# A change to a kernel

A Trainium2 kernel in Tile for eight cores. Each change is traced through the code before it is run; then its result is given, and at the end why.

## The inputs

From the reference program:

~~~python
D_MODEL = 2048
BATCH = 1
SEQ = 256
DEPTH = 1
N_HEADS_A = 16
D_LAT = 256
D_HEAD_A = 128
D_ATTN = N_HEADS_A * D_HEAD_A
N_HEADS_IDX = 16
D_IDX = 64
TOPK_MAX = 256
Q_BLOCK = 128
D_RNN = 2048
N_BLK_RNN = 16
D_BLK_RNN = D_RNN // N_BLK_RNN
CONV_W = 4
LRU_C = 8.0
N_BUCKETS = 32
MAX_DIST = 128
ALPHA = (2 * DEPTH) ** 0.25
BETA = (8 * DEPTH) ** -0.25
LN_EPS = 1e-5
IN_SIZES = (N_HEADS_A * D_LAT, D_LAT, D_ATTN, N_HEADS_IDX * D_IDX, D_IDX, N_HEADS_IDX,
            D_RNN, D_RNN, D_MODEL, D_MODEL)
D_IN = sum(IN_SIZES)
SPLIT_POINTS = tuple(int(v) for v in np.cumsum(IN_SIZES)[:-1])
kernel_name = "hybrid_dsa_rglru_gated_deepnorm"
_drawn_inputs = setup_float32
def setup_float32(seed: int = 0) -> dict:
    key = jax.random.key(0)
    ks = jax.random.split(key, 18)
    f32 = jnp.float32
    nrm = lambda k, shape, s: jax.random.normal(k, shape, f32) * s
    u = jax.random.uniform(ks[9], (DEPTH, D_RNN), f32, 0.9, 0.999)
    p = u ** (1.0 / LRU_C)
    lru_lambda = jnp.log(p) - jnp.log1p(-p)
    return {
        "x": jax.random.normal(ks[0], (BATCH, SEQ, D_MODEL), f32),
        "w_in": nrm(ks[1], (DEPTH, D_MODEL, D_IN), D_MODEL ** -0.5),
        "kv_norm_g": 1.0 + nrm(ks[2], (DEPTH, D_LAT), 0.02),
        "w_uv": nrm(ks[3], (DEPTH, N_HEADS_A, D_LAT, D_HEAD_A), D_LAT ** -0.5),
        "w_branch_a": nrm(ks[4], (DEPTH, D_ATTN, D_MODEL), BETA * D_ATTN ** -0.5),
        "conv_w": nrm(ks[5], (DEPTH, CONV_W, D_RNN), CONV_W ** -0.5),
        "conv_b": nrm(ks[6], (DEPTH, D_RNN), 0.02),
        "w_gate_a": nrm(ks[7], (DEPTH, N_BLK_RNN, D_BLK_RNN, D_BLK_RNN), D_BLK_RNN ** -0.5),
        "b_gate_a": nrm(ks[8], (DEPTH, D_RNN), 0.02),
        "w_gate_x": nrm(ks[10], (DEPTH, N_BLK_RNN, D_BLK_RNN, D_BLK_RNN), D_BLK_RNN ** -0.5),
        "b_gate_x": nrm(ks[11], (DEPTH, D_RNN), 0.02),
        "lru_lambda": lru_lambda,
        "w_branch_b": nrm(ks[12], (DEPTH, D_RNN, D_MODEL), BETA * D_RNN ** -0.5),
        "rel_bias": nrm(ks[13], (N_BUCKETS, N_HEADS_A), 0.5),
        "w_out": nrm(ks[14], (DEPTH, D_MODEL, D_MODEL), BETA * D_MODEL ** -0.5),
        "ln_g": 1.0 + nrm(ks[15], (DEPTH, D_MODEL), 0.02),
        "ln_b": nrm(ks[16], (DEPTH, D_MODEL), 0.02),
    }
def setup_float32(seed=0):
    import zlib
    import numpy as np
    out = dict(_drawn_inputs(seed))
    spreads = {}
    factors = {'kv_norm_g': 8.0,
     'conv_b': 59.504,
     'w_gate_a': 32.112,
     'b_gate_a': 64.0,
     'b_gate_x': 64.0,
     'lru_lambda': 29.464,
     'rel_bias': 6.067,
     'ln_g': 7.535,
     'ln_b': 7.967,
     'w_gate_x': 8.0}
    for name, (base, spread) in spreads.items():
        noise = np.random.default_rng([zlib.crc32(name.encode()), seed]).standard_normal(out[name].shape)
        drawn = base * np.exp(spread * noise) if base else spread * noise
        out[name] = __import__('jax').numpy.asarray(drawn.astype(out[name].dtype))
    for name, factor in factors.items():
        out[name] = (out[name] * factor).astype(out[name].dtype)
    return out
def setup_inputs():
    return {k: jnp.asarray(v).astype(jnp.bfloat16) for k, v in setup_float32(0).items()}
~~~

## The kernel

This version passes the check below. Lines that stand in the diff are not repeated here, as marked.

~~~python
import math
import numpy as np
import ml_dtypes
import concourse.bass as bass
from concourse import mybir
BF = mybir.dt.bfloat16
F32 = mybir.dt.float32
AF = mybir.ActivationFunctionType
OP = mybir.AluOpType
X = mybir.AxisListType.X
EIGHT = ("core_a", "core_b", "hbm")
GROUPS = [list(range(8))]
ALPHA = 2 ** 0.25
EPS = 1e-5
BIG = -1.0e30
TAKEN = -(2.0 ** 127)
Q_LAT, C_KV, A_GATE, Q_IDX, K_IDX, W_IDX, X_RNN, R_GATE, G_A, G_B = (
    0, 4096, 4352, 6400, 7424, 7488, 7504, 9552, 11600, 13648)
def input_shard_spec():
    return {
        "w_uv": (None, EIGHT, None, None),
        "w_branch_a": (None, None, EIGHT),
        "w_branch_b": (None, None, EIGHT),
        "w_out": (None, None, EIGHT),
        "conv_w": (None, None, EIGHT),
        "conv_b": (None, EIGHT),
        "w_gate_a": (None, EIGHT, None, None),
        "b_gate_a": (None, EIGHT),
        "w_gate_x": (None, EIGHT, None, None),
# ... lines 30 to 35 stand in the diff
    nf = np.maximum(n, 1).astype(np.float32)
    large = 16 + (np.log(nf / np.float32(16)) / np.float32(math.log(128 / 16)) * np.float32(16)).astype(np.int32)
    large = np.minimum(large, 31)
    return np.where(n < 16, n, large)
def _tables():
    bf = ml_dtypes.bfloat16
    hot = np.zeros((33, 512), np.float32)
    dist = 255 - np.arange(512)
    b = _bucket(dist)
    for m in range(512):
        if dist[m] >= 0:
            hot[b[m], m] = 16.0
        else:
            hot[32, m] = BIG
    causal = np.zeros((8, 32, 256), np.float32)
    keys = np.arange(256)
    for c in range(8):
        for i in range(32):
            q = (i // 16) * 128 + 16 * c + i % 16
            causal[c, i, keys > q] = BIG
    sel = np.zeros((128, 48), np.float32)
    for p in range(128):
        sel[p, p % 32] = 1.0
# ... lines 59 to 65 stand in the diff
    hot_np, causal_np, sel_np = _tables()
    hot_d = nc.inline_tensor(hot_np, name="hot_table")
    causal_d = nc.inline_tensor(causal_np, name="causal_table")
    sel_d = nc.inline_tensor(sel_np, name="sel_table")
    toep_d = nc.dram_tensor("toep_scratch", [2, 512], BF)
    pid = nc.sync.partition_id()
    with (
        tc.sbuf_pool(name="sb", bufs=1) as sb,
        tc.psum_pool(name="ptp", bufs=2) as ptp,
        tc.psum_pool(name="pmm", bufs=4) as pmm,
# ... lines 76 to 187 stand in the diff
            nc.vector.tensor_copy(prT[:], tpp[:])
# ... lines 189 to 280 stand in the diff
            la = sb.tile([128, 2, 256], F32, name="la")
# ... lines 282 to 401 stand in the diff
~~~

## The check

Each version is built for the chip and then run in the instruction-level simulator with its race detector on. The run must end, and the outputs must be finite and agree with the reference within bounds. A version can fail by a data race, a semaphore race, a deadlock, NaN or inf, wrong values, a read of memory that it has not written, or a refusal by the build. The simulator fills memory that was never written with NaN and refuses most reads of bytes that still belong to an earlier tile. Tile gives a tile its slot at its first write; tiles of one tag take their slots in the order in which the code first writes them, while other ready work may be reordered; a deadlock over slots is found when the kernel is built.

## Change 1, to the kernel above

~~~diff
--- before.py
+++ after.py
@@ -30,6 +30,8 @@
         "b_gate_x": (None, EIGHT),
         "lru_lambda": (None, EIGHT),
         "rel_bias": (None, EIGHT),
+        "ln_g": (None, EIGHT),
+        "ln_b": (None, EIGHT),
     }
 def _bucket(dist):
     n = np.maximum(dist, 0)
@@ -59,7 +61,7 @@
     for half in range(2):
         for par in range(2):
             for r in range(4):
-                sel[2 * (4 * half + r) + par, 32 + half * 8 + par * 4 + r] = 1.0
+                sel[64 + 2 * (4 * half + r) + par, 32 + half * 8 + par * 4 + r] = 1.0
     return hot.astype(bf), causal.reshape(256, 256).astype(bf), sel.astype(bf)
 def kernel(tc, ins, outs):
     nc = tc.nc
@@ -76,112 +78,136 @@
         tc.psum_pool(name="plg", bufs=2) as plg,
     ):
         cT = sb.tile([128, 2, 256], F32, name="cT")
-        kT = sb.tile([128, 256], F32, name="kT")
-        wq = sb.tile([16, 32], F32, name="wq")
-        Q = sb.tile([128, 8, 32], F32, name="Q")
+        kw = sb.tile([80, 256], F32, name="kw")
+        wq = sb.tile([80, 32], F32, name="wq")
+        Q = sb.tile([64, 2, 8, 32], F32, name="Q")
         M = sb.tile([128, 2, 256], BF, name="M")
         H = sb.tile([128, 8, 2, 256], BF, name="H")
         A = [sb.tile([128, 8, 2, 128], BF, name=f"A{i}") for i in range(2)]
         G = [sb.tile([128, 8, 2, 128], BF, name=f"G{i}") for i in range(2)]
-        Y = [sb.tile([128, 8, 134], mybir.dt.int32, name=f"Y{i}") for i in range(2)]
-        shared = [cT, kT, wq, Q, M, H, *A, *G, *Y]
-        with tc.collective(replica_groups=GROUPS, shared_outs=[t[:] for t in shared], sems=10) as cc:
-            s_e1, s_q, s_m, s_h, s_a0, s_a1, s_g0, s_g1, s_y0, s_y1 = cc.sems
-            s_a, s_g, s_y = (s_a0, s_a1), (s_g0, s_g1), (s_y0, s_y1)
+        S = [sb.tile([128, 8, 6], F32, name=f"S{i}") for i in range(2)]
+        Y = [sb.tile([128, 8, 256], BF, name=f"Y{i}") for i in range(2)]
+        shared = [cT, kw, wq, Q, M, H, *A, *G, *S, *Y]
+        with (
+            tc.collective(replica_groups=GROUPS, shared_outs=[t[:] for t in shared], sems=12) as cc,
+            tc.manual_schedule(),
+        ):
+            s_e1, s_q, s_m, s_h, s_a0, s_a1, s_g0, s_g1, s_s0, s_s1, s_y0, s_y1 = cc.sems
+            s_a, s_g, s_s, s_y = (s_a0, s_a1), (s_g0, s_g1), (s_s0, s_s1), (s_y0, s_y1)
             w = ins["w_in"][0].rearrange("(k p) c -> p k c", p=128)
             xd = ins["x"][0].rearrange("(b p) d -> p b d", p=128)
+            queue = []
+            def cols(start, n, per=None):
+                return w[:, :, bass.ds(pid * (per or n) + start, n)]
+            def bulk(name, src, n=256, tag=None, parts=2):
+                box = []
+                k = 16 // parts
+                def part(i):
+                    if not box:
+                        box.append(sb.tile([128, 16, n], BF, name=name, tag=tag or name))
+                    return nc.sync.dma_start(out=box[0][:, i * k:(i + 1) * k, :], in_=src[:, i * k:(i + 1) * k, :])
+                queue.extend((part, i) for i in range(parts))
+                return box
+            def pump(n, inst=None):
+                for _ in range(n):
+                    if queue:
+                        f, i = queue.pop(0)
+                        dma = f(i)
+                        if inst is not None:
+                            tc.add_manual_dep(dma.ins, inst.ins.name, mybir.DependencyInfo(mybir.DependencyClass.Sync, mybir.DependencyReason.DATA), reason="paced load")
             x_sb = [sb.tile([128, 2, 512], BF, name=f"x{c}") for c in range(4)]
-            for c in range(4):
+            def load_x(c):
                 nc.sync.dma_start(out=x_sb[c][:], in_=xd[:, :, c * 512:(c + 1) * 512])
-            def load(name, start, n, per=None):
-                t = sb.tile([128, 16, n], BF, name=name)
-                nc.sync.dma_start(out=t[:], in_=w[:, :, bass.ds(pid * (per or n) + start, n)])
-                return t
+            w_xr = bulk("w_xr", cols(X_RNN, 256))
+            w_qi = bulk("w_qi", cols(Q_IDX, 128), 128, parts=1)
+            w_ql = [bulk(f"w_ql{h}", cols(Q_LAT + h * 256, 256, per=512)) for h in range(2)]
+            w_rg = bulk("w_rg", cols(R_GATE, 256))
+            w_ag = bulk("w_ag", cols(A_GATE, 256))
+            w_gb = bulk("w_gb", cols(G_B, 256))
+            w_ga = bulk("w_ga", cols(G_A, 256))
+            wB = bulk("w_bb", ins["w_branch_b"][0].rearrange("(k p) c -> p k c", p=128), tag="w_xr")
+            wA = bulk("w_ba", ins["w_branch_a"][0].rearrange("(k p) c -> p k c", p=128))
+            wO = bulk("w_o", ins["w_out"][0].rearrange("(k p) c -> p k c", p=128), tag="w_ql0")
+            xs = sb.tile([128, 2, 256], BF, name="xs")
+            queue.append((lambda i: nc.sync.dma_start(out=xs[:], in_=xd[:, :, bass.ds(pid * 256, 256)]), 0))
+            lngb = sb.tile([128, 2, 256], BF, name="lngb")
+            for i, n in enumerate(("ln_g", "ln_b")):
+                queue.append((lambda i, n=n: nc.sync.dma_start(out=lngb[:, i], in_=ins[n][0:1, :].to_broadcast([128, 256])), i))
+            load_x(0)
+            load_x(1)
+            pump(1)
+            load_x(2)
+            load_x(3)
+            pump(1)
             ws = sb.tile([128, 16, 42], BF, name="ws")
-            nc.sync.dma_start(out=ws[:, :, 0:16], in_=w[:, :, bass.ds(pid * 16 + C_KV, 16)])
-            nc.sync.dma_start(out=ws[:, :, 16:32], in_=w[:, :, bass.ds(pid * 16 + C_KV + 128, 16)])
-            nc.sync.dma_start(out=ws[:, :, 32:40], in_=w[:, :, bass.ds(pid * 8 + K_IDX, 8)])
-            nc.sync.dma_start(out=ws[:, :, 40:42], in_=w[:, :, bass.ds(pid * 2 + W_IDX, 2)])
-            w_qi = load("w_qi", Q_IDX, 128)
+            nc.sync.dma_start(out=ws[:, :, 0:32], in_=cols(C_KV, 32))
+            nc.sync.dma_start(out=ws[:, :, 32:42], in_=cols(K_IDX, 10))
+            pump(1)
+            pr = sb.tile([18, 128], BF, name="pr")
+            nc.sync.dma_start(out=pr[0:8], in_=ins["conv_w"][0].rearrange("k (b p) -> (k b) p", p=128))
+            for i, n in enumerate(("conv_b", "b_gate_a", "b_gate_x", "lru_lambda")):
+                nc.sync.dma_start(out=pr[8 + 2 * i:10 + 2 * i], in_=ins[n][0].rearrange("(b p) -> b p", p=128))
+            for u in range(2):
+                nc.sync.dma_start(out=pr[16 + u:17 + u].rearrange("o (r p) -> o r p", p=16),
+                                  in_=ins["kv_norm_g"].rearrange("o (r u p) -> u o r p", u=2, p=16)[u])
+            wga = sb.tile([128, 2, 128], BF, name="wga")
+            nc.sync.dma_start(out=wga[:], in_=ins["w_gate_a"][0].rearrange("n d e -> d n e"))
+            wgx = sb.tile([128, 2, 128], BF, name="wgx")
+            nc.sync.dma_start(out=wgx[:], in_=ins["w_gate_x"][0].rearrange("n d e -> d n e"))
+            sel = sb.tile([128, 48], BF, name="sel")
+            nc.sync.dma_start(out=sel[:], in_=sel_d[:, :])
             causal = sb.tile([32, 256], BF, name="causal")
             nc.sync.dma_start(out=causal[:], in_=causal_d[bass.ds(pid * 32, 32), :])
-            w_xr = load("w_xr", X_RNN, 256)
-            pr = sb.tile([18, 128], BF, name="pr")
-            nc.scalar.dma_start(out=pr[0:8], in_=ins["conv_w"][0].rearrange("k (b p) -> (k b) p", p=128))
-            for i, n in enumerate(("conv_b", "b_gate_a", "b_gate_x", "lru_lambda", "kv_norm_g")):
-                nc.scalar.dma_start(out=pr[8 + 2 * i:10 + 2 * i], in_=ins[n][0].rearrange("(b p) -> b p", p=128))
-            sel = sb.tile([128, 48], BF, name="sel")
-            nc.scalar.dma_start(out=sel[:], in_=sel_d[:, :])
             hot = sb.tile([33, 512], BF, name="hot")
-            nc.scalar.dma_start(out=hot[:], in_=hot_d[:, :])
+            nc.sync.dma_start(out=hot[:], in_=hot_d[:, :])
             rb = sb.tile([33, 2], BF, name="rb")
-            nc.gpsimd.memset(rb[:], 1.0)
-            nc.scalar.dma_start(out=rb[0:32], in_=ins["rel_bias"][:, :])
-            wga = sb.tile([128, 2, 128], BF, name="wga")
-            nc.scalar.dma_start(out=wga[:], in_=ins["w_gate_a"][0].rearrange("n d e -> d n e"))
-            wgx = sb.tile([128, 2, 128], BF, name="wgx")
-            nc.scalar.dma_start(out=wgx[:], in_=ins["w_gate_x"][0].rearrange("n d e -> d n e"))
-            w_ql = [load(f"w_ql{h}", Q_LAT + h * 256, 256, per=512) for h in range(2)]
-            w_rg = load("w_rg", R_GATE, 256)
-            wuv = sb.tile([128, 2, 2, 128], BF, name="wuv")
-            for h in range(2):
-                nc.sync.dma_start(out=wuv[:, :, h, :], in_=ins["w_uv"][0, h].rearrange("(u p) e -> p u e", p=128))
-            w_ag = load("w_ag", A_GATE, 256)
-            w_ga = load("w_ga", G_A, 256)
-            w_gb = load("w_gb", G_B, 256)
-            big = {}
-            for n in ("w_branch_b", "w_branch_a", "w_out"):
-                big[n] = sb.tile([128, 16, 256], BF, name=n, tag={"w_out": "w_ql1", "w_branch_b": "w_xr"}.get(n, n))
-                nc.sync.dma_start(out=big[n][:], in_=ins[n][0].rearrange("(k p) c -> p k c", p=128))
-            xs = sb.tile([128, 2, 256], BF, name="xs")
-            nc.sync.dma_start(out=xs[:], in_=xd[:, :, bass.ds(pid * 256, 256)])
-            lngb = sb.tile([128, 2, 2048], BF, name="lngb", tag="w_ql0")
-            lng, lnb = lngb[:, 0], lngb[:, 1]
-            nc.sync.dma_start(out=lng, in_=ins["ln_g"][0:1, :].to_broadcast([128, 2048]))
-            nc.sync.dma_start(out=lnb, in_=ins["ln_b"][0:1, :].to_broadcast([128, 2048]))
             ident = sb.tile([128, 128], BF, name="ident")
             nc.gpsimd.memset(ident[:], 1.0)
             nc.gpsimd.affine_select(out=ident[:], in_=ident[:], pattern=[[-1, 128]], compare_op=OP.is_equal,
                                     fill=0.0, base=0, channel_multiplier=1)
+            nc.gpsimd.memset(rb[:], 1.0)
+            nc.sync.dma_start(out=rb[0:32], in_=ins["rel_bias"][:, :])
+            pump(2)
             flip = sb.tile([128, 128], BF, name="flip")
             nc.gpsimd.memset(flip[:], 1.0)
             nc.gpsimd.affine_select(out=flip[:], in_=flip[:], pattern=[[1, 128]], compare_op=OP.is_equal,
                                     fill=0.0, base=-127, channel_multiplier=1)
-            pw = sb.tile([128, 2], F32, name="pw")
-            nc.gpsimd.memset(pw[:, 0:1], 0.5)
-            nc.gpsimd.memset(pw[:, 1:2], -0.5)
+            pw = sb.tile([128, 1], F32, name="pw")
+            nc.gpsimd.memset(pw[:], -0.5)
             ones32 = sb.tile([128, 128], F32, name="ones32")
             nc.gpsimd.memset(ones32[:], 1.0)
+            xp = sb.tile([128, 2, 260], F32, name="xp")
+            nc.gpsimd.memset(xp[:, :, 0:3], 0.0)
             sel32 = sb.tile([128, 32], F32, name="sel32")
             nc.gpsimd.tensor_copy(sel32[:], sel[:, 0:32])
             xT = sb.tile([128, 16, 256], BF, name="xT")
+            psx = [pmm.tile([128, 256], F32, name="mm") for _ in range(2)]
             for c in range(4):
                 tp = ptp.tile([128, 4, 256], BF, name="tp")
                 for kk in range(4):
                     for b in range(2):
                         nc.tensor.transpose(tp[:, kk, b * 128:(b + 1) * 128], x_sb[c][:, b, kk * 128:(kk + 1) * 128], ident[:])
-                if c % 2 == 0:
-                    nc.vector.tensor_copy(xT[:, 4 * c:4 * c + 4, :], tp[:])
-                else:
-                    nc.scalar.copy(xT[:, 4 * c:4 * c + 4, :], tp[:])
-            def proj(wt, c0, m=128):
+                nc.vector.tensor_copy(xT[:, 4 * c:4 * c + 2, :], tp[:, 0:2])
+                nc.scalar.copy(xT[:, 4 * c + 2:4 * c + 4, :], tp[:, 2:4])
+                if c % 2:
+                    for j in range(2):
+                        for k in range(4 * c - 4, 4 * c + 4):
+                            nc.tensor.matmul(psx[j][:], lhsT=w_xr[0][:, k, j * 128:(j + 1) * 128], rhs=xT[:, k, :], start=(k == 0), stop=(k == 15))
+            def proj(lhsT, m=128, n=1, n2=0, mid=None):
                 ps = pmm.tile([128, 256], F32, name="mm")
                 for k in range(16):
-                    nc.tensor.matmul(ps[:m], lhsT=wt[:, k, c0:c0 + m], rhs=xT[:, k, :], start=(k == 0), stop=(k == 15))
+                    inst = nc.tensor.matmul(ps[:m], lhsT=lhsT(k), rhs=xT[:, k, :], start=(k == 0), stop=(k == 15))
+                    if k == 0:
+                        pump(n, inst)
+                    if k == 7:
+                        pump(n2, inst)
+                        if mid:
+                            mid()
                 return ps
-            ps = proj(ws, 0, 42)
-            sh = sb.tile([42, 256], F32, name="sh")
-            nc.vector.tensor_copy(sh[:], ps[:42])
-            inc = cc.remote_dma_broadcast_einops(cT[:], sh[0:32], remote_sem=s_e1, repeat="R (u p) f -> S (R p) u f", sizes=dict(u=2))
-            inc += cc.remote_dma_broadcast_einops(kT[0:64], sh[32:40], remote_sem=s_e1, repeat="R p f -> S (R p) f")
-            inc += cc.remote_dma_broadcast_einops(kT[64:128], sh[32:40], remote_sem=s_e1, repeat="R p f -> S (R p) f")
-            inc += cc.remote_dma_broadcast_einops(wq[:], sh[40:42], remote_sem=s_e1, rearrange="R p (b S q) -> S (R p) (b q)", sizes=dict(b=2, S=8))
-            cc.wait_inc(s_e1, inc, acquire=[cT[:], kT[:], wq[:]])
-            ps = proj(w_qi, 0)
-            qi = sb.tile([128, 256], F32, name="qi")
-            nc.vector.tensor_copy(qi[:], ps[:])
-            inc = cc.remote_dma_broadcast_einops(Q[:], qi[:], remote_sem=s_q, rearrange="R p (b S q) -> S p R (b q)", sizes=dict(b=2, S=8))
-            cc.wait_inc(s_q, inc, acquire=[Q[:]])
+            def half(box, j):
+                return lambda k: box[0][:, k, j * 128:(j + 1) * 128]
+            for j in range(2):
+                nc.scalar.copy(xp[:, j, 3:259], psx[j][:])
             tpp = ptp.tile([128, 18], BF, name="tp")
             nc.tensor.transpose(tpp[:], pr[:], ident[0:18, 0:18])
             prT = sb.tile([128, 18], F32, name="prT")
@@ -189,92 +215,51 @@
             hb = sb.tile([128, 4], F32, name="hb")
             nc.vector.tensor_scalar(hb[:], prT[:, 10:14], 0.5, None, OP.mult)
             sp4 = sb.tile([128, 2], F32, name="sp4")
-            nc.scalar.activation(sp4[:], prT[:, 14:16], AF.Softplus, scale=-1.0)
-            nc.vector.tensor_scalar(sp4[:], sp4[:], 4.0, None, OP.mult)
-            psb = plg.tile([128, 512], F32, name="lg")
-            nc.tensor.matmul(psb[0:2], lhsT=rb[:], rhs=hot[:], start=True, stop=True)
-            fb = sb.tile([2, 512], BF, name="fb")
-            nc.scalar.copy(fb[:], psb[0:2])
-            nc.scalar.dma_start(out=toep_d[:, :], in_=fb[:])
-            T = sb.tile([128, 2, 256], BF, name="T")
-            src = toep_d[:, :]
-            src = bass.AP(tensor=src.tensor, offset=0, ap=[[1, 128], [512, 2], [1, 256]])
-            Tr = sb.tile([128, 2, 256], BF, name="Tr")
-            nc.scalar.dma_start(out=Tr[:], in_=src)
-            psb = plg.tile([128, 2, 256], F32, name="lg")
-            nc.tensor.matmul(psb[:].rearrange("p h j -> p (h j)"), lhsT=flip[:], rhs=Tr[:].rearrange("p h j -> p (h j)"), start=True, stop=True)
-            nc.scalar.copy(T[:], psb[:])
-            xp = sb.tile([128, 2, 260], F32, name="xp")
-            nc.gpsimd.memset(xp[:, :, 0:3], 0.0)
+            ps = proj(lambda k: ws[:, k, :], 42, n=0)
+            sh = sb.tile([42, 256], F32, name="sh")
+            nc.vector.tensor_copy(sh[:], ps[:42])
+            inc = cc.remote_dma_broadcast_einops(cT[:], sh[0:32], remote_sem=s_e1, repeat="R (u p) f -> S (R p) u f", sizes=dict(u=2))
+            inc += cc.remote_dma_broadcast_einops(kw[:], sh[32:42], remote_sem=s_e1, repeat="R p f -> S (R p) f")
+            inc += cc.remote_dma_broadcast_einops(wq[:], sh[32:42], remote_sem=s_e1, rearrange="R p (b S q) -> S (R p) (b q)", sizes=dict(b=2, S=8))
+            cc.wait_inc(s_e1, inc, acquire=[cT[:], kw[:], wq[:]])
             xc = sb.tile([128, 2, 256], F32, name="xc")
             xcb = sb.tile([128, 2, 256], BF, name="xcb")
             for j in range(2):
-                ps = proj(w_xr, j * 128)
-                nc.scalar.copy(xp[:, j, 3:259], ps[:])
                 nc.vector.tensor_scalar(xc[:, j], xp[:, j, 0:256], prT[:, j:j + 1], prT[:, 8 + j:9 + j], OP.mult, OP.add)
                 for k in range(1, 4):
                     nc.vector.scalar_tensor_tensor(xc[:, j], xp[:, j, k:k + 256], prT[:, 2 * k + j:2 * k + j + 1], xc[:, j], OP.mult, OP.add)
+            ps = proj(lambda k: w_qi[0][:, k, :], n=0)
+            qi = sb.tile([128, 256], F32, name="qi")
+            nc.scalar.copy(qi[:], ps[:])
+            inc = 0
+            for h in range(2):
+                inc += cc.remote_dma_broadcast_einops(Q[:, h], qi[64 * h:64 * h + 64], remote_sem=s_q, rearrange="R p (b S q) -> S p R (b q)", sizes=dict(b=2, S=8))
+            cc.wait_inc(s_q, inc, acquire=[Q[:]])
+            nc.scalar.activation(sp4[:], prT[:, 14:16], AF.Softplus, scale=-1.0)
+            nc.vector.tensor_scalar(sp4[:], sp4[:], 4.0, None, OP.mult)
+            for j in range(2):
                 nc.scalar.copy(xcb[:, j], xc[:, j])
-            Aw = sb.tile([16, 16, 32], F32, name="Aw")
-            nc.vector.tensor_tensor(Aw[:], wq[:].unsqueeze(1).to_broadcast([16, 16, 32]),
-                                    sel[0:16, 32:48].unsqueeze(2).to_broadcast([16, 16, 32]), OP.mult)
-            psw = plg.tile([128, 4], F32, name="lg")
-            for o in range(4):
-                nc.tensor.matmul(psw[:, o:o + 1], lhsT=Aw[:, 4 * o:4 * o + 4, :].rearrange("h r q -> h (r q)"), rhs=ones32[0:16, 0:1], start=True, stop=True)
-            w4 = sb.tile([128, 4], F32, name="w4")
-            nc.vector.tensor_copy(w4[:], psw[:])
-            st = sb.tile([128, 4, 256], F32, name="st")
-            acc = sb.tile([128, 256], F32, name="acc")
-            for o in range(4):
-                half, par = o // 2, o % 2
-                pss = plg.tile([128, 256], F32, name="lg")
-                nc.tensor.matmul(pss[:], lhsT=Q[64 * par:64 * par + 64, 4 * half:4 * half + 4, :].rearrange("d r q -> d (r q)"),
-                                 rhs=kT[64 * par:64 * par + 64, :], start=True, stop=True)
-                nc.scalar.activation(st[:, o], pss[:], AF.Relu)
-                if o == 0:
-                    nc.vector.tensor_scalar(acc[:], st[:, o], w4[:, o:o + 1], None, OP.mult)
-                else:
-                    nc.vector.scalar_tensor_tensor(acc[:], st[:, o], w4[:, o:o + 1], acc[:], OP.mult, OP.add)
-            psc = plg.tile([128, 256], F32, name="lg")
-            nc.tensor.matmul(psc[0:32], lhsT=sel32[:], rhs=acc[:], start=True, stop=True)
-            work = [sb.tile([32, 256], F32, name=f"work{i}") for i in range(2)]
-            nc.vector.tensor_tensor(work[0][:], psc[0:32], causal[:], OP.add)
-            m8 = sb.tile([32, 8, 8], F32, name="m8")
-            for r in range(8):
-                a, b = work[r % 2], work[1 - r % 2]
-                nc.vector.max(m8[:, r], a[:])
-                nc.vector.match_replace(b[:], m8[:, r], a[:], TAKEN)
-            mk = sb.tile([32, 256], BF, name="mk")
-            nc.vector.tensor_scalar(mk[:], work[0][:], TAKEN, BIG, OP.not_equal, OP.mult)
-            inc = cc.remote_dma_broadcast_einops(M[:], mk[:], remote_sem=s_m, repeat="R (b q) f -> S (R q) b f", sizes=dict(b=2))
-            cc.wait_inc(s_m, inc, acquire=[M[:]])
-            sq = sb.tile([128, 2, 256], F32, name="sq")
-            nc.vector.tensor_tensor(sq[:], cT[:], cT[:], OP.mult)
-            pss = plg.tile([128, 2], F32, name="lg")
-            for t in range(2):
-                for u in range(2):
-                    nc.tensor.matmul(pss[:, t:t + 1], lhsT=sq[:, u, t * 128:(t + 1) * 128], rhs=ones32[:, 0:1], start=(u == 0), stop=(u == 1))
-            ms = sb.tile([128, 2], F32, name="ms")
-            nc.vector.tensor_scalar(ms[:], pss[:], 1.0 / 256, EPS, OP.mult, OP.add)
-            nc.gpsimd.tensor_tensor(ms[:], ms[:], pw[:, 1:2].to_broadcast([128, 2]), OP.pow)
-            dg = sb.tile([128, 2, 128], F32, name="dg")
-            rs = plg.tile([128, 256], F32, name="lg")
-            for t in range(2):
-                nc.vector.tensor_scalar(dg[:, t], ident[:], ms[:, t:t + 1], None, OP.mult)
-                nc.tensor.matmul(rs[:, t * 128:(t + 1) * 128], lhsT=ones32[:], rhs=dg[:, t], start=True, stop=True)
-            cn = sb.tile([128, 2, 256], BF, name="cn")
-            for u in range(2):
-                nc.vector.scalar_tensor_tensor(cn[:, u], cT[:, u], prT[:, 16 + u:17 + u], rs[:], OP.mult, OP.mult)
-            qT = sb.tile([128, 2, 2, 256], BF, name="qT")
+            fb = sb.tile([2, 512], BF, name="fb")
+            psb = plg.tile([128, 512], F32, name="lg")
+            nc.tensor.matmul(psb[0:2], lhsT=rb[:], rhs=hot[:], start=True, stop=True)
+            nc.scalar.copy(fb[:], psb[0:2])
+            nc.gpsimd.dma_start(out=toep_d[:, :], in_=fb[:])
+            Tr = sb.tile([128, 2, 256], BF, name="Tr")
+            nc.gpsimd.dma_start(out=Tr[:], in_=bass.AP(tensor=toep_d[:, :].tensor, offset=0, ap=[[1, 128], [512, 2], [1, 256]]))
+            wuv = sb.tile([128, 2, 2, 128], BF, name="wuv")
             for h in range(2):
                 for u in range(2):
-                    ps = proj(w_ql[h], u * 128)
-                    nc.scalar.copy(qT[:, h, u], ps[:])
+                    nc.gpsimd.dma_start(out=wuv[:, u, h, :], in_=ins["w_uv"][0, h].rearrange("(r u p) e -> u r p e", u=2, p=16)[u])
+            qT = sb.tile([128, 2, 2, 256], BF, name="qT")
+            def q_pass(h, u, **kw_):
+                ps = proj(lambda k: w_ql[h][0][:, k, :].rearrange("p (r u c) -> p u r c", u=2, c=16)[:, u], **kw_)
+                nc.scalar.copy(qT[:, h, u], ps[:])
+            q_pass(0, 0, n=1, n2=1)
             tr = sb.tile([128, 2, 256], F32, name="tr")
             tx = sb.tile([128, 2, 256], F32, name="tx")
             for j in range(2):
                 for g, (wg, t) in enumerate(((wga, tr), (wgx, tx))):
-                    ps = pmm.tile([128, 256], F32, name="mm")
+                    ps = plg.tile([128, 256], F32, name="lg")
                     nc.tensor.matmul(ps[:], lhsT=wg[:, j], rhs=xcb[:, j], start=True, stop=True)
                     nc.scalar.activation(t[:, j], ps[:], AF.Tanh, scale=0.5, bias=hb[:, 2 * g + j:2 * g + j + 1])
                 nc.vector.tensor_scalar(tr[:, j], tr[:, j], 1.0, sp4[:, j:j + 1], OP.add, OP.mult)
@@ -282,120 +267,197 @@
             u_ = sb.tile([128, 2, 256], F32, name="u_")
             nc.scalar.activation(la[:], tr[:], AF.Exp, scale=-1.0)
             nc.scalar.activation(u_[:], tr[:], AF.Tanh, scale=0.5)
-            m1 = sb.tile([128, 2, 256], F32, name="m1")
-            nc.scalar.activation(u_[:], u_[:], AF.Sqrt)
-            nc.vector.scalar_tensor_tensor(m1[:], la[:], 1.0, u_[:], OP.add, OP.mult)
-            nc.vector.memset(m1[:, :, 0:1], 1.0)
             nc.vector.scalar_tensor_tensor(tx[:], tx[:], 1.0, xc[:], OP.add, OP.mult)
-            nc.vector.scalar_tensor_tensor(tx[:], tx[:], 0.5, m1[:], OP.mult, OP.mult)
-            hs = sb.tile([128, 2, 256], F32, name="hs", tag="tr")
-            for j in range(2):
-                nc.vector.tensor_tensor_scan(hs[:, j], la[:, j], tx[:, j], 0.0, OP.mult, OP.add)
+            q_pass(0, 1)
+            Aw = sb.tile([80, 16, 32], F32, name="Aw")
+            nc.vector.tensor_tensor(Aw[64:80], wq[64:80].unsqueeze(1).to_broadcast([16, 16, 32]),
+                                    sel[64:80, 32:48].unsqueeze(2).to_broadcast([16, 16, 32]), OP.mult)
+            sq = sb.tile([128, 2, 256], F32, name="sq")
+            nc.scalar.activation(sq[:], cT[:], AF.Square)
+            psw = plg.tile([128, 4], F32, name="lg")
+            for o in range(4):
+                nc.tensor.matmul(psw[:, o:o + 1], lhsT=Aw[64:80, 4 * o:4 * o + 4, :].rearrange("h r q -> h (r q)"), rhs=ones32[64:80, 0:1], start=True, stop=True)
+            w4 = sb.tile([128, 4], F32, name="w4")
+            nc.vector.tensor_copy(w4[:], psw[:])
+            st = sb.tile([128, 4, 256], F32, name="st")
+            acc = sb.tile([128, 256], F32, name="acc")
+            def score(o):
+                hf, par = o // 2, o % 2
+                pss = plg.tile([128, 256], F32, name="lg")
+                nc.tensor.matmul(pss[:], lhsT=Q[:, par, 4 * hf:4 * hf + 4, :].rearrange("d r q -> d (r q)"), rhs=kw[0:64, :], start=True, stop=True)
+                nc.scalar.activation(st[:, o], pss[:], AF.Relu)
+                if o == 0:
+                    nc.vector.tensor_scalar(acc[:], st[:, o], w4[:, o:o + 1], None, OP.mult)
+                else:
+                    nc.vector.scalar_tensor_tensor(acc[:], st[:, o], w4[:, o:o + 1], acc[:], OP.mult, OP.add)
+            score(0)
+            score(1)
+            q_pass(1, 0, mid=lambda: (score(2), score(3)))
+            psq = plg.tile([128, 2], F32, name="lg")
+            for t in range(2):
+                for u in range(2):
+                    nc.tensor.matmul(psq[:, t:t + 1], lhsT=sq[:, u, t * 128:(t + 1) * 128], rhs=ones32[:, 0:1], start=(u == 0), stop=(u == 1))
+            psc = plg.tile([128, 256], F32, name="lg")
+            def fold():
+                nc.tensor.matmul(psc[0:32], lhsT=sel32[:], rhs=acc[:], start=True, stop=True)
+            q_pass(1, 1, mid=fold)
+            work = [sb.tile([32, 256], F32, name=f"work{i}") for i in range(2)]
+            nc.vector.tensor_tensor(work[0][:], psc[0:32], causal[:], OP.add)
+            m8 = sb.tile([32, 8, 8], F32, name="m8")
+            def rank(rounds):
+                for r in rounds:
+                    a, b = work[r % 2], work[1 - r % 2]
+                    nc.vector.max(m8[:, r], a[:])
+                    nc.vector.match_replace(b[:], m8[:, r], a[:], TAKEN)
             def silu2(ps, out, t):
                 nc.scalar.activation(t, ps[:], AF.Tanh, scale=0.5)
                 nc.vector.scalar_tensor_tensor(out, t, 1.0, ps[:], OP.add, OP.mult)
+            rank(range(0, 2))
+            ms = sb.tile([128, 2], F32, name="ms")
+            nc.vector.tensor_scalar(ms[:], psq[:], 1.0 / 256, EPS, OP.mult, OP.add)
+            nc.gpsimd.tensor_tensor(ms[:], ms[:], pw[:].to_broadcast([128, 2]), OP.pow)
             tg = sb.tile([128, 2, 256], F32, name="tg")
             rg = sb.tile([128, 2, 256], F32, name="rg")
             hg = sb.tile([128, 2, 256], BF, name="hg")
-            for j in range(2):
-                ps = proj(w_rg, j * 128)
-                silu2(ps, rg[:, j], tg[:, j])
-                nc.vector.tensor_tensor(hg[:, j], rg[:, j], hs[:, j], OP.mult)
+            ps = proj(half(w_rg, 0))
+            rank(range(2, 4))
+            dg = sb.tile([128, 2, 128], F32, name="dg")
+            rs = plg.tile([128, 256], F32, name="lg")
+            for t in range(2):
+                nc.vector.tensor_scalar(dg[:, t], ident[:], ms[:, t:t + 1], None, OP.mult)
+                nc.tensor.matmul(rs[:, t * 128:(t + 1) * 128], lhsT=ones32[:], rhs=dg[:, t], start=True, stop=True)
+            silu2(ps, rg[:, 0], tg[:, 0])
+            rank(range(4, 6))
+            ps = proj(half(w_rg, 1))
+            silu2(ps, rg[:, 1], tg[:, 1])
+            nc.scalar.activation(u_[:], u_[:], AF.Sqrt)
+            rank(range(6, 8))
+            mk = sb.tile([32, 256], BF, name="mk")
+            nc.vector.tensor_scalar(mk[:], work[0][:], TAKEN, BIG, OP.not_equal, OP.mult)
+            inc = cc.remote_dma_broadcast_einops(M[:], mk[:], remote_sem=s_m, repeat="R (b q) f -> S (R q) b f", sizes=dict(b=2))
+            cc.wait_inc(s_m, inc, acquire=[M[:]])
+            cn = sb.tile([128, 2, 256], BF, name="cn")
+            for u in range(2):
+                nc.vector.scalar_tensor_tensor(cn[:, u], cT[:, u], prT[:, 16 + u:17 + u], rs[:], OP.mult, OP.mult)
+            m1 = sb.tile([128, 2, 256], F32, name="m1")
+            nc.vector.scalar_tensor_tensor(m1[:], la[:], 1.0, u_[:], OP.add, OP.mult)
+            nc.vector.memset(m1[:, :, 0:1], 1.0)
+            nc.vector.scalar_tensor_tensor(tx[:], tx[:], 0.5, m1[:], OP.mult, OP.mult)
+            hs = sb.tile([128, 2, 256], F32, name="hs", tag="tr")
+            for j in range(2):
+                nc.vector.tensor_tensor_scan(hs[:, j], la[:, j], tx[:, j], 0.0, OP.mult, OP.add)
+            nc.vector.tensor_tensor(hg[:], rg[:], hs[:], OP.mult)
             inc = cc.remote_dma_broadcast_einops(H[:], hg[:], remote_sem=s_h, repeat="R p j f -> S p R j f")
             cc.wait_inc(s_h, inc, acquire=[H[:]])
             ta = sb.tile([128, 2, 256], F32, name="ta", tag="xp")
             ag = sb.tile([128, 2, 256], F32, name="ag")
-            for j in range(2):
-                ps = proj(w_ag, j * 128)
-                silu2(ps, ag[:, j], ta[:, j])
+            T = sb.tile([128, 2, 256], BF, name="T")
+            psb = plg.tile([128, 512], F32, name="lg")
+            nc.tensor.matmul(psb[:], lhsT=flip[:], rhs=Tr[:].rearrange("p h j -> p (h j)"), start=True, stop=True)
+            nc.scalar.copy(T[:].rearrange("p h j -> p (h j)"), psb[:])
+            ps = proj(half(w_ag, 0))
+            silu2(ps, ag[:, 0], ta[:, 0])
             cv = sb.tile([128, 2, 256], BF, name="cv")
             for s in range(2):
                 ps = plg.tile([128, 256], F32, name="lg")
                 for u in range(2):
                     nc.tensor.matmul(ps[:], lhsT=cn[:, u, s * 128:(s + 1) * 128], rhs=wuv[:, u].rearrange("p h e -> p (h e)"), start=(u == 0), stop=(u == 1))
                 nc.scalar.copy(cv[:, s], ps[:])
-            B1 = sb.tile([128, 2, 256], F32, name="B1")
-            B0 = sb.tile([128, 2, 128], F32, name="B0")
-            nc.vector.tensor_tensor(B0[:], T[:, :, 128:256], M[:, 0, 0:128].unsqueeze(1).to_broadcast([128, 2, 128]), OP.add)
-            nc.vector.tensor_tensor(B1[:], T[:], M[:, 1].unsqueeze(1).to_broadcast([128, 2, 256]), OP.add)
-            ao = [sb.tile([128, 2, 128], BF, name=f"ao{i}") for i in range(2)]
+            ps = proj(half(w_ag, 1))
+            silu2(ps, ag[:, 1], ta[:, 1])
+            B = [sb.tile([128, 2, 128 * (b + 1)], F32, name=f"B{b}") for b in range(2)]
             for b in range(2):
                 n = 128 * (b + 1)
+                nc.vector.tensor_tensor(B[b][:], T[:, :, 128 * (1 - b):256], M[:, b, 0:n].unsqueeze(1).to_broadcast([128, 2, n]), OP.add)
+            ao = [sb.tile([128, 2, 128], BF, name=f"ao{i}") for i in range(2)]
+            P, PT = {}, {}
+            def softmax(b):
+                n = 128 * (b + 1)
+                pl = []
                 for h in range(2):
                     ps = plg.tile([128, 256], F32, name="lg")
                     for u in range(2):
                         nc.tensor.matmul(ps[:, :n], lhsT=qT[:, h, u, b * 128:(b + 1) * 128], rhs=cn[:, u, :n], start=(u == 0), stop=(u == 1))
-                    L = sb.tile([128, 256], F32, name=f"L{b}{h}")
-                    mx = sb.tile([128, 4], F32, name=f"mx{b}{h}")
-                    nc.vector.tensor_tensor(L[:, :n], ps[:, :n], (B1 if b else B0)[:, h], OP.add)
-                    nc.vector.reduce_max(mx[:, 0:1], L[:, :n], axis=X)
-                    nc.vector.tensor_scalar(mx[:, 1:2], mx[:, 0:1], -1.0 / 16, None, OP.mult)
-                    P = sb.tile([128, 256], BF, name=f"P{b}{h}")
-                    nc.scalar.activation(P[:, :n], L[:, :n], AF.Exp, scale=1.0 / 16, bias=mx[:, 1:2], accum_out=mx[:, 2:3])
-                    nc.vector.reciprocal(mx[:, 3:4], mx[:, 2:3])
-                    nc.vector.tensor_scalar(P[:, :n], P[:, :n], mx[:, 3:4], None, OP.mult)
-                    tp = ptp.tile([128, 2, 128], BF, name="tp")
+                    pl.append(ps)
+                L = sb.tile([128, 2, 256], F32, name=f"L{b}")
+                mx = sb.tile([128, 2, 4], F32, name=f"mx{b}")
+                for h in range(2):
+                    P[b, h] = sb.tile([128, 256], BF, name=f"P{b}{h}")
+                    nc.vector.tensor_tensor(L[:, h, :n], pl[h][:, :n], B[b][:, h], OP.add)
+                    nc.vector.reduce_max(mx[:, h, 0:1], L[:, h, :n], axis=X)
+                    nc.vector.tensor_scalar(mx[:, h, 1:2], mx[:, h, 0:1], -1.0 / 16, None, OP.mult)
+                    nc.scalar.activation(P[b, h][:, :n], L[:, h, :n], AF.Exp, scale=1.0 / 16, bias=mx[:, h, 1:2], accum_out=mx[:, h, 2:3])
+                for h in range(2):
+                    nc.vector.reciprocal(mx[:, h, 3:4], mx[:, h, 2:3])
+                    nc.vector.tensor_scalar(P[b, h][:, :n], P[b, h][:, :n], mx[:, h, 3:4], None, OP.mult)
+            def turn(b):
+                tp = ptp.tile([128, 2, 2, 128], BF, name="tp")
+                for h in range(2):
                     for s in range(b + 1):
-                        nc.tensor.transpose(tp[:, s], P[:, s * 128:(s + 1) * 128], ident[:])
-                    PT = sb.tile([128, 2, 128], BF, name=f"PT{b}{h}")
-                    nc.scalar.copy(PT[:, :b + 1], tp[:, :b + 1])
-                    po = pmm.tile([128, 256], F32, name="mm")
+                        nc.tensor.transpose(tp[:, h, s], P[b, h][:, s * 128:(s + 1) * 128], ident[:])
+                PT[b] = sb.tile([128, 2, 2, 128], BF, name=f"PT{b}")
+                nc.scalar.copy(PT[b][:, :, :b + 1], tp[:, :, :b + 1])
+            def values(b):
+                po = plg.tile([128, 256], F32, name="lg")
+                for h in range(2):
                     for s in range(b + 1):
-                        nc.tensor.matmul(po[:, :128], lhsT=cv[:, s, h * 128:(h + 1) * 128], rhs=PT[:, s], start=(s == 0), stop=(s == b))
-                    nc.vector.tensor_tensor(ao[b][:, h], po[:, :128], ag[:, h, b * 128:(b + 1) * 128], OP.mult)
+                        nc.tensor.matmul(po[:, h * 128:(h + 1) * 128], lhsT=cv[:, s, h * 128:(h + 1) * 128], rhs=PT[b][:, h, s], start=(s == 0), stop=(s == b))
+                nc.vector.tensor_tensor(ao[b][:], po[:].rearrange("p (h t) -> p h t", h=2), ag[:, :, b * 128:(b + 1) * 128], OP.mult)
                 inc = cc.remote_dma_broadcast_einops(A[b][:], ao[b][:], remote_sem=s_a[b], repeat="R p j f -> S p R j f")
                 cc.wait_inc(s_a[b], inc, acquire=[A[b][:]])
             t_ga = sb.tile([128, 2, 256], F32, name="t_ga")
             t_gb = sb.tile([128, 2, 256], F32, name="t_gb")
-            for wt, t in ((w_gb, t_gb), (w_ga, t_ga)):
-                for j in range(2):
-                    ps = proj(wt, j * 128)
-                    nc.scalar.activation(t[:, j], ps[:], AF.Tanh, scale=0.5)
-            wB, wA, wO = big["w_branch_b"], big["w_branch_a"], big["w_out"]
+            def gate(box, t, j, mid=None):
+                ps = proj(half(box, j), mid=mid)
+                nc.scalar.activation(t[:, j], ps[:], AF.Tanh, scale=0.5)
+            gate(w_gb, t_gb, 0)
+            softmax(0)
+            gate(w_gb, t_gb, 1, mid=lambda: softmax(1))
+            turn(0)
+            gate(w_ga, t_ga, 0, mid=lambda: values(0))
+            turn(1)
+            gate(w_ga, t_ga, 1, mid=lambda: values(1))
             mb = sb.tile([128, 2, 256], F32, name="mb")
             for j in range(2):
                 ps = pmm.tile([128, 256], F32, name="mm")
                 for k in range(16):
-                    nc.tensor.matmul(ps[:], lhsT=wB[:, k, j * 128:(j + 1) * 128], rhs=H[:, k // 2, k % 2], start=(k == 0), stop=(k == 15))
+                    inst = nc.tensor.matmul(ps[:], lhsT=wB[0][:, k, j * 128:(j + 1) * 128], rhs=H[:, k // 2, k % 2], start=(k == 0), stop=(k == 15))
+                    if k == 0:
+                        pump(4, inst)
                 nc.vector.scalar_tensor_tensor(mb[:, j], t_gb[:, j], 1.0, ps[:], OP.add, OP.mult)
             ma = sb.tile([128, 2, 256], F32, name="ma")
             mg = [sb.tile([128, 2, 128], BF, name=f"mg{i}") for i in range(2)]
+            xa = sb.tile([128, 2, 256], F32, name="xa")
             for b in range(2):
                 tok = slice(b * 128, (b + 1) * 128)
                 for j in range(2):
                     ps = pmm.tile([128, 256], F32, name="mm")
                     for k in range(16):
-                        nc.tensor.matmul(ps[:, :128], lhsT=wA[:, k, j * 128:(j + 1) * 128], rhs=A[b][:, k // 2, k % 2], start=(k == 0), stop=(k == 15))
+                        nc.tensor.matmul(ps[:, :128], lhsT=wA[0][:, k, j * 128:(j + 1) * 128], rhs=A[b][:, k // 2, k % 2], start=(k == 0), stop=(k == 15))
                     nc.vector.scalar_tensor_tensor(ma[:, j, tok], t_ga[:, j, tok], 1.0, ps[:, :128], OP.add, OP.mult)
                     nc.vector.tensor_tensor(mg[b][:, j], ma[:, j, tok], mb[:, j, tok], OP.add)
                 inc = cc.remote_dma_broadcast_einops(G[b][:], mg[b][:], remote_sem=s_g[b], repeat="R p j f -> S p R j f")
                 cc.wait_inc(s_g[b], inc, acquire=[G[b][:]])
-            xa = sb.tile([128, 2, 256], F32, name="xa")
             nc.vector.tensor_scalar(xa[:], xs[:], ALPHA, None, OP.mult)
+            od = outs[0][0].rearrange("(b p) d -> p b d", p=128)
+            yf = [sb.tile([128, 256], F32, name=f"yf{b}") for b in range(2)]
             for b in range(2):
                 ps = pmm.tile([128, 256], F32, name="mm")
                 for k in range(16):
-                    nc.tensor.matmul(ps[:], lhsT=G[b][:, k // 2, k % 2], rhs=wO[:, k], start=(k == 0), stop=(k == 15))
-                yf = sb.tile([128, 256], F32, name=f"yf{b}")
-                nc.vector.scalar_tensor_tensor(yf[:], ps[:], 0.25, xa[:, b], OP.mult, OP.add)
-                ys = sb.tile([128, 134], mybir.dt.int32, name=f"ys{b}")
-                nc.scalar.copy(ys[:, 0:128].bitcast(BF), yf[:])
-                nc.vector.bn_stats(ys[:, 128:134].bitcast(F32), yf[:])
-                inc = cc.remote_dma_broadcast_einops(Y[b][:], ys[:], remote_sem=s_y[b], repeat="R p f -> S p R f")
+                    nc.tensor.matmul(ps[:], lhsT=G[b][:, k // 2, k % 2], rhs=wO[0][:, k], start=(k == 0), stop=(k == 15))
+                nc.vector.scalar_tensor_tensor(yf[b][:], ps[:], 0.25, xa[:, b], OP.mult, OP.add)
+                sm = sb.tile([128, 6], F32, name=f"sm{b}")
+                nc.vector.bn_stats(sm[:], yf[b][:])
+                inc = cc.remote_dma_broadcast_einops(S[b][:], sm[:], remote_sem=s_s[b], repeat="R p f -> S p R f")
+                cc.wait_inc(s_s[b], inc, acquire=[S[b][:]])
+                mv = sb.tile([128, 4], F32, name=f"mv{b}")
+                nc.vector.bn_aggr(mv[:, 0:2], S[b][:])
+                nc.vector.tensor_scalar(mv[:, 3:4], mv[:, 1:2], EPS, None, OP.add)
+                nc.gpsimd.tensor_tensor(mv[:, 2:3], mv[:, 3:4], pw[:], OP.pow)
+                yn = sb.tile([128, 256], F32, name=f"yn{b}")
+                yo = sb.tile([128, 256], BF, name=f"yo{b}")
+                nc.vector.scalar_tensor_tensor(yn[:], yf[b][:], mv[:, 0:1], lngb[:, 0], OP.subtract, OP.mult)
+                nc.vector.scalar_tensor_tensor(yo[:], yn[:], mv[:, 2:3], lngb[:, 1], OP.mult, OP.add)
+                inc = cc.remote_dma_broadcast_einops(Y[b][:], yo[:], remote_sem=s_y[b], repeat="R p f -> S p R f")
                 cc.wait_inc(s_y[b], inc, acquire=[Y[b][:]])
-            o2 = sb.tile([128, 2, 2048], BF, name="o2", tag="w_rg")
-            od = outs[0][0].rearrange("(b p) d -> p b d", p=128)
-            for b in range(2):
-                mv = sb.tile([128, 4], F32, name=f"mv{b}")
-                sts = sb.tile([128, 8, 6], F32, name=f"sts{b}")
-                nc.vector.tensor_copy(sts[:], Y[b][:, :, 128:134].bitcast(F32))
-                nc.vector.bn_aggr(mv[:, 0:2], sts[:])
-                nc.vector.tensor_scalar(mv[:, 3:4], mv[:, 1:2], EPS, None, OP.add)
-                nc.gpsimd.tensor_tensor(mv[:, 2:3], mv[:, 3:4], pw[:, 1:2], OP.pow)
-                o = o2[:, b]
-                for c in range(2):
-                    cs = slice(c * 1024, (c + 1) * 1024)
-                    nc.vector.tensor_scalar(o[:, cs].rearrange("p (r f) -> p r f", f=256), Y[b][:, 4 * c:4 * c + 4, 0:128].bitcast(BF), mv[:, 0:1], mv[:, 2:3], OP.subtract, OP.mult)
-                    nc.vector.tensor_tensor(o[:, cs], o[:, cs], lng[:, cs], OP.mult)
-                    nc.vector.tensor_tensor(o[:, cs], o[:, cs], lnb[:, cs], OP.add)
-                    (nc.sync if c == 0 else nc.scalar).dma_start(out=od[:, b, cs], in_=o[:, cs])
+                nc.sync.dma_start(out=od[:, b], in_=Y[b][:].rearrange("p r f -> p (r f)"))
~~~

### Trace

1. Hunks in order.
 - Shard spec: `ln_g` and `ln_b` become per-core [1,256].
 - `_tables`: head-selector rows move to 64..79.
 - Shared buffers: `kT` becomes `kw` [80,256], `wq` is [80,32], `Q` is [64,2,8,32], `S` is added, `Y` becomes BF [128,8,256]; 12 semaphores; `tc.manual_schedule()`.
 - Loads: the `queue`/`bulk`/`pump` scheme; tags `w_xr` (reused by `w_bb`) and `w_ql0` (reused by `w_o`).
 - `psx` projection is interleaved with the transposes; latent columns get a new partition order; conv and gates move.
 - Scores, ranking and attention are split into helpers and interleaved with `proj`.
 - Tail: statistics are exchanged, each core normalises its 256 columns, then `Y` is exchanged and stored.

2. Is each weight loaded before its first read? The queue holds xr 2, qi 1, ql0 2, ql1 2, rg 2, ag 2, gb 2, ga 2, wB 2, wA 2, wO 2, xs 1, lngb 2 = 24 entries. The plain pumps 1+1+1+2 issue five: xr, qi, ql0. `q_pass(0, 0, n=1, n2=1)` brings ql1 whole (7). The next four projections bring rg0, rg1, ag0, ag1 (8 to 11). rg is complete at `q_pass(1, 0)`, before `proj(half(w_rg, 0))`; ag completes during that projection, before `proj(half(w_ag, 0))`. The second rg projection and the first ag one bring gb; the second ag one and the first gb gate bring ga (15). The last three gates bring wB0, wB1, wA0 (18). `pump(4, inst)` at mb j=0 brings wA1, wO0, wO1, xs (22); at j=1 both lngb rows (24). Every consumer comes later in the text than its last part, and no `box[0]` is indexed while empty.

3. Can the pacing edge or a reused tag close a cycle? `add_manual_dep(dma.ins, inst.ins.name, ...)` orders the load behind a matmul already issued. `w_bb` takes the `w_xr` slot, whose last reader is the `psx` loop; `w_o` takes `w_ql0`, whose last readers are the two `q_pass(0, ...)`. Both sets of readers stand before the pump that writes the new tile. `hs` takes `tr` after the Exp and Tanh reads, and `ta` takes `xp` after the conv. All edges run forward in the text.

4. PSUM: ptp 2, pmm 4, plg 2 tiles, one bank each, makes eight banks. `psx` holds two mm slots with open groups in separate banks, so neither `first_mm` clears the other's bits. The `tp` halves are read by VectorE and ScalarE from one bank; two such reads would collide, but Tile serialises same-bank accesses of two engines to one tensor.

5. Does the two-slot `lg` tag stall? First writes run psb, four gates, psw, scores 0..3, psq, psc, rs, psb, two cv, pairs for softmax 0 and 1, po, po. psc's matmul is inside `q_pass(1, 1, mid=fold)`, after score 3's Relu was issued. rs needs one free slot: the `work[0]` add, which reads psc, and the `ms` read of psq both precede it. The flip psb needs the other slot: those two reads have freed both. The two cv tiles need the slots of rs, read by `cn` earlier, and of psb, copied to `T` earlier. softmax(1) needs softmax(0)'s two tiles, whose `L` adds are already issued. Each release stands before the next writer.

6. Interleaved groups: scores, fold, softmax and values run inside an open `proj` group but write `lg` banks. In `values(1)` both heads share one bank. Head 0's s=0 and s=1 finish before head 1's start clears the bits; head 1 writes other columns and head 0's data stays. psq and rs complete column group by column group likewise.

7. Index branch. `cols(K_IDX, 10)` reads 7424+10*pid; core 0 has 7424..7433, core 7 has 7494..7503. The 80 columns are K_IDX's 64 followed by W_IDX's 16, contiguous because 7424+64=7488. `(R p)` with p=10 puts column 10R+p in that row, so `kw[0:64]` is all keys and `wq[64:80]` all weights, although core 6 mixes kinds. Rows 0..63 of `wq` are never read. Head 2R+par sits at row 64+2R+par, which is the selector's row with R=4*half+r; column half*8+par*4+r is 4o+r. The `Aw` inputs and output start at partition 64 alike, so no quadrant mismatch; its matmuls use partitions 64..79 on both operands.

8. `Q[:, h]` receives `qi[64h:64h+64]`; `Q[:, par, 4*hf:4*hf+4, :]` is [64,4,32], giving 128 output rows against `kw[0:64]`. Its two increments are summed before one wait on s_q.

9. Latent order. Core R sends columns 32R+16u+p to `cT` partition 16R+p, half u. Norm weights: row 16+u holds g[32r+16u+p] at 16r+p. `wuv` uses `"(r u p) e -> u r p e"`, giving the same row at partition 16r+p. `q_pass` picks `"p (r u c) -> p u r c"`, so its output row 16r+c is the same latent. All four agree; the contraction is invariant.

10. Are the new access patterns legal? The `wuv` source is [8,16,128] against a [128,128] destination. The counts match and the split of 128 rows is on the DRAM side only; the SBUF side still steps partitions in dim 0. Whether the builder wants equal ranks, the Trainium skill does not say. The stationary [128,8,16] of `q_pass` keeps partitions in dim 0 with two free dims. Both remain small build risks.

11. Does `Tr` read `toep_d` before it is written? Both DMAs are on gpsimd, and one queue does not order them, as the Trainium skill's DMA page warns. Both accesses name the `toep_d` tensor in DRAM, and Tile tracks read-after-write and supplies the wait. The largest index, 127+512+255=894, is below 1024.

12. Conv and RNN: `xp[:, :, 0:3]` is zeroed, 3:259 copied; taps read 0..258. `m1` row 0 is set to 1.0 after its product. Ranking: eight rounds split 2+2+2+2; round 7 writes `work[0]`, which `mk` reads.

13. Partial tiles: `turn(0)` writes `tp[:, h, 0]` only, and copies `[:, :, :1]`; `values(0)` reads s=0 only. `B[0]` is 128 wide with `T[:, :, 128:256]`, `B[1]` 256 wide. No unwritten column is read.

14. Tail. `sm` holds bn_stats of 256 columns; `S` gathers eight. `bn_aggr` gives mean and variance over 2048. (yf-mean)*g*rstd+b uses lngb's local 256 columns, matching the `w_out` shard and `xs` at pid*256. `pw` is now a single -0.5 column, as both pow uses need. `Y` rank order gives column 256R+f in the store. S and Y have separate semaphores per block, each met once; sources `sm{b}`, `yo{b}` are distinct, so nothing overwrites one being sent.

15. Cross-core order: every send stands before its own wait on every core, all cores run the same text, so no wait depends on a later send.

16. No fault was followed to a failure. The riskiest new accesses are the permuted `wuv` load, closed on values by the matching norm and `q_pass` rearranges, and the reuse of `w_ql0` by `w_o`, closed by its readers at `q_pass(0, 1)`. Some build risk remains over the operand shapes. The forecast is that the version passes.

Verdict before the run: it passes the check (chance of passing: 82 in 100).

### Result

The version was refused by the build.

~~~text
AssertionError: matmul: the stationary operand (lhsT) lowers to [[4096, 128], [32, 8], [1, 16]], which must be a [K, M] pattern with exactly one free dimension (got 3 dims including the partition dim); slice or rearrange lhsT so its free dims merge (the compiler back end: "RHS AP can only have one free dimension")
~~~

## Trying a fix

The message refuses a `lhsT` lowering to `[[4096, 128], [32, 8], [1, 16]]`. In `q_pass`, `w_ql[h][0]` has rows of 16*256 = 4096 elements; `"p (r u c) -> p u r c"` with `[:, u]` takes 8 runs of 16 columns, 32 apart, which cannot merge. Step 10 noticed the two free dims but left them as a small risk. The changed `q_pass` line set it off. The other printed stationaries merge, `Q` as 4*32 = 128 adjacent elements.

A repair must give the array 128 columns at one step and keep one latent order shared by `q_pass`, `cT`, the norm weights and `wuv`. Packing the half into a contiguous tile does this, and leaves the single 32-column latent load intact. Its 16*128 BF elements exactly fit the `w_qi` slot, last read before the first `q_pass`.

~~~diff
--- before.py
+++ after.py
@@ -253,5 +253,8 @@
             qT = sb.tile([128, 2, 2, 256], BF, name="qT")
             def q_pass(h, u, **kw_):
-                ps = proj(lambda k: w_ql[h][0][:, k, :].rearrange("p (r u c) -> p u r c", u=2, c=16)[:, u], **kw_)
+                wp = sb.tile([128, 16, 128], BF, name="wp", tag="w_qi")
+                nc.vector.tensor_copy(wp[:].rearrange("p k (r c) -> p k r c", c=16),
+                                      w_ql[h][0][:].rearrange("p k (r u c) -> p k u r c", u=2, c=16)[:, :, u])
+                ps = proj(lambda k: wp[:, k, :], **kw_)
                 nc.scalar.copy(qT[:, h, u], ps[:])
             q_pass(0, 0, n=1, n2=1)
~~~

The stationary operand becomes 128 adjacent columns, in the same order 16r+c as before, so values agree with `cT` and `cn`. The copy has three free dims on both sides. Reusing the `w_qi` slot adds no SBUF; each copy waits for the previous pass's matmuls, and every such edge runs forward in the text. `w_o` then waits for the copies. What remains is a second fault hidden behind this build stop, in the permuted `wuv` load, the exchanges or the long manual schedule. Chance of passing: 70 in 100.

The patched version passed the check.

The run confirms that packing each latent half into `wp` removes the refusal; the patched version was not run on a chip. The patch cures the fault and keeps the latent order and the single 32-column load. It gives up reading `w_ql` directly: each pass's matmuls follow a VectorE copy, and each later copy waits until the previous pass has read the single `wp` slot. No other printed stationary operand needs mending.

## Why change 1 failed

The deciding rule is the builder's, as its message gives it: after the partition dim, a stationary operand may keep one free dimension. Before the change a loop over `h` and `u` passed `u * 128` to `proj`, which took 128 adjacent columns of `w_ql[h]`, so the operand already had one free dim. The norm weights and `wuv` followed that plain split of the latents.

On a chip. The build refuses this version, so no program exists and nothing reaches a chip.

The trace in hindsight. Step 10 went wrong: "The stationary [128,8,16] of `q_pass` keeps partitions in dim 0 with two free dims." It wrote down the fatal shape, then treated it as a small build risk; no rule was cited that allows a stationary operand two free dims. Writing the steps out would have shown a gap between the runs. `Aw` offers a contrast: its slice also names two free dims, but they merge.

Step 9's latent order is consistent in arithmetic, and the patched version passed with it unchanged. The `wuv` load, which step 10 doubted and step 16 named among the riskiest accesses, also stands unchanged in the patched version, so it builds and its values agree. In step 12, "`m1` row 0" should read column 0 of each half.

To carry over. When a change slices or rearranges a matmul's stationary operand, write its free dims as [step, count] pairs and check that they merge into one; outside DoubleRow, free dims that do not merge, such as runs of columns with a gap between them, are refused by the build.
